# A change to a kernel

A Trainium2 kernel in Tile. Each change is traced through the code before it is run; then its result is given, and at the end why.

## The inputs

From the reference program:

~~~python
D_MODEL = 1024
BATCH = 1
SEQ = 2048
DEPTH = 1
EPS = 1e-6
D_MIX = D_MODEL
POOL_WINDOWS = (2, 4, 8, 16)
POOL_GROUPS = 4
D_POOL = D_MIX // 4
POOL_GROUP_DIM = D_POOL // POOL_GROUPS
D_SSD = D_MIX // 2
SSD_HEAD_DIM = 64
SSD_HEADS = D_SSD // SSD_HEAD_DIM
SSD_GROUPS = 2
SSD_STATE = 128
SSD_CONV = 4
SSD_CHUNK = 128
D_SSD_XBC = D_SSD + 2 * SSD_GROUPS * SSD_STATE
D_MLSTM = D_MIX // 4
MLSTM_HEAD_DIM = 64
MLSTM_HEADS = D_MLSTM // MLSTM_HEAD_DIM
MLSTM_CONV = 4
MLSTM_CHUNK = 128
D_FF = 2816
FFN_CONV = 3
IN_SIZES = (D_POOL, D_SSD, D_SSD_XBC, SSD_HEADS, 2 * D_MLSTM, D_MLSTM, D_MLSTM, MLSTM_HEADS, MLSTM_HEADS)
IN_COLS = D_POOL + D_SSD + D_SSD_XBC + SSD_HEADS + 4 * D_MLSTM + 2 * MLSTM_HEADS
kernel_name = "hybrid_pool_ssd_mlstm_convffn"
_first_inputs = setup_inputs
_narrow_inputs = setup_inputs
~~~

The reference program's inputs, by name, type and shape:

~~~text
x: float32 [1, 2048, 1024]
pre_mix_norm: float32 [1, 1024]
w_in: float32 [1, 1024, 2832]
pool_w: float32 [1, 4, 64, 64]
pool_b: float32 [1, 256]
pool_scale: float32 [1, 256]
ssd_conv_w: float32 [1, 4, 1024]
ssd_conv_b: float32 [1, 1024]
ssd_dt_bias: float32 [1, 8]
ssd_a_log: float32 [1, 8]
ssd_d: float32 [1, 8]
ssd_norm: float32 [1, 512]
mlstm_conv_w: float32 [1, 4, 512]
mlstm_conv_b: float32 [1, 512]
mlstm_i_bias: float32 [1, 4]
mlstm_f_bias: float32 [1, 4]
mlstm_norm: float32 [1, 256]
w_out: float32 [1, 1024, 1024]
post_mix_norm: float32 [1, 1024]
pre_ffn_norm: float32 [1, 1024]
ffn_w_up: float32 [1, 1024, 5632]
ffn_conv_w: float32 [1, 3, 5632]
ffn_conv_b: float32 [1, 5632]
ffn_w_down: float32 [1, 2816, 1024]
post_ffn_norm: float32 [1, 1024]
~~~

## The kernel

This version passes the check below. Parts that the changes do not touch are left out, as marked.

~~~python
from contextlib import ExitStack
import concourse.bass as bass
import concourse.tile as tile
from concourse import mybir
from concourse.masks import make_identity
from concourse._compat import with_exitstack
F32 = mybir.dt.float32
F32R = mybir.dt.float32r
BF16 = mybir.dt.bfloat16
AF = mybir.ActivationFunctionType
ALU = mybir.AluOpType
PSUM = bass.MemoryType.PSUM
P = 128
DM = 1024
SEQ = 2048
TB = 512
NB = SEQ // TB
NCK = TB // P
KT = DM // P
DFF = 2816
NFT = DFF // P
EPS = 1e-6
C_POOL, C_Z, C_X, C_B, C_C, C_DT, C_Q, C_K, C_VO, C_IF = (
    0, 256, 768, 1280, 1536, 1792, 1800, 2056, 2312, 2824)
class Ring:
    def __init__(self, pool, bufs=1, psum=False):
        self.pool, self.bufs, self.psum, self.tags = pool, bufs, psum, {}
    def adopt(self, tag, tiles):
        self.tags[tag] = [tiles, 0, None, None]
    def tile(self, shape, dtype, tag, name=None, bufs=None):
        n = 1
        for d in shape[1:]:
            n *= d
        if tag not in self.tags:
            self.tags[tag] = [[], 0, 512 if self.psum else n, P if self.psum else shape[0]]
        r = self.tags[tag]
        k = len(r[0]) if r[2] is None else bufs or self.bufs
        if len(r[0]) < k:
            r[0].append(self.pool.tile([r[3], r[2]], dtype, tag=f"{tag}_{len(r[0])}",
                                       name=f"{tag}_{len(r[0])}", bufs=1))
        t = r[0][r[1] % k]
        r[1] += 1
        t = t[:shape[0], :n]
        if len(shape) == 3:
            t = t.rearrange("p (a b) -> p a b", a=shape[1])
        elif len(shape) == 4:
            t = t.rearrange("p (a b c) -> p a b c", a=shape[1], b=shape[2])
        return t
# ... lines 49 to 55 left out
):
    nc = tc.nc
    V, S, G, T = nc.vector, nc.scalar, nc.gpsimd, nc.tensor
    x2d, xT2d, out2d = x[0], x_t[0], out[0]
    w_in, w_out, w_up, w_down = w_in[0], w_out[0], ffn_w_up[0], ffn_w_down[0]
    dram = ctx.enter_context(tc.tile_pool(name="dram", bufs=1, space=bass.MemoryType.DRAM))
    mixT_d = [dram.tile([DM, TB], F32, tag=f"mixT{s}", name=f"mixT{s}") for s in range(NB)]
    acs_d = [dram.tile([NCK * 8, P], F32, tag=f"acs{s}", name=f"acs{s}") for s in range(NB)]
    mx_d = [dram.tile([NCK * 4, P], F32, tag=f"mx{s}", name=f"mx{s}") for s in range(NB)]
    x2_d = [dram.tile([TB, DM], F32, tag=f"x2_{s}", name=f"x2_{s}") for s in range(NB)]
    hT_d = [dram.tile([DM, 2 * TB], F32, tag=f"hT{s}", name=f"hT{s}") for s in range(2)]
    T4_d = [dram.tile([512, TB], F32, tag=f"T4_{s}", name=f"T4_{s}") for s in range(2)]
    upS_d = [dram.tile([P, 2048], F32, tag=f"upS{j}", name=f"upS{j}") for j in range(NFT)]
    aop_d = [[dram.tile([P, 2 * TB], F32, tag=f"aop{k}_{i}", name=f"aop{k}_{i}") for i in range(7)]
             for k in range(NFT // 2)]
    c1_d = [dram.tile([P, DM], F32, tag=f"c1_{t}", name=f"c1_{t}") for t in range(8)]
    const = ctx.enter_context(tc.tile_pool(name="const", bufs=1))
    wpool = Ring(ctx.enter_context(tc.tile_pool(name="wpool", bufs=1)))
    shared = ctx.enter_context(tc.tile_pool(name="shared", bufs=1))
    T_mem = [shared.tile([P, 4, 2, TB], F32R, name=f"T{i}") for i in range(2)]
    acc_mem = [shared.tile([P, 4 * DM], F32, name=f"acc{i}") for i in range(2)]
    sh = Ring(shared, 3)
    sb = Ring(shared, 2)
    nw = {}
    for nm in ("post_mix", "pre_ffn"):
        nw[nm] = shared.tile([P, DM], F32, tag=nm, name=nm)
    junk = shared.tile([P, DM], BF16, name="junk")
    sh.adopt("acc", [m[:, i * DM:(i + 1) * DM] for m in acc_mem for i in range(4)])
    psm = Ring(ctx.enter_context(tc.tile_pool(name="psm", bufs=1, space=PSUM)), 4, True)
    pss = Ring(ctx.enter_context(tc.tile_pool(name="pss", bufs=1, space=PSUM)), 4, True)
    ident = const.tile([P, P], F32, name="ident")
    make_identity(nc, ident)
    mhalf = const.tile([P, 4], F32, name="mhalf")
    V.memset(mhalf, -0.5)
    def bc(ap, shape):
        return ap.broadcast_to(shape)
    def load_w(src, a, b, nsplit):
        raw = wpool.tile([P, a, b], F32, tag="wraw", name="wraw", bufs=2)
        nc.sync.dma_start(out=raw, in_=src)
        sp = wpool.tile([P, 2, a, b], F32R, tag="wsp", name="wsp", bufs=nsplit)
        S.copy(out=sp[:, 0], in_=raw)
        V.tensor_tensor(out=sp[:, 1], in0=raw, in1=sp.bitcast(F32)[:, 0], op=ALU.subtract)
        return sp
    def w_cols(w, k0, nk, c0, ncol):
        return w[k0 * P:(k0 + nk) * P, c0:c0 + ncol].rearrange("(k p) c -> p k c", p=P)
    def mm3(acc, lw, lx, first, last, goes_on=False):
        T.matmul(out=acc, lhsT=lw[0], rhs=lx[0], start=first, stop=False, skip_group_check=goes_on)
        T.matmul(out=acc, lhsT=lw[0], rhs=lx[1], start=False, stop=False, skip_group_check=goes_on)
        T.matmul(out=acc, lhsT=lw[1], rhs=lx[0], start=False, stop=last, skip_group_check=goes_on)
    def rstd_from(ss, n, shape, pool, tag, bufs=2):
        ve = pool.tile(shape, F32, tag=tag + "v", name="ve", bufs=bufs)
        V.tensor_scalar(out=ve, in0=ss, scalar1=1.0 / n, scalar2=EPS, op0=ALU.mult, op1=ALU.add)
        G.tensor_tensor(out=ve, in0=ve, in1=mhalf[:, :shape[1]], op=ALU.pow)
        return ve
    def split_transposed(y, dst, tok):
        for hf in range(2):
            ps = pss.tile([P, 4, P], F32, tag="sm", name="ps_tr")
            for j in range(4):
                kt = hf * 4 + j
                T.transpose(out=ps[:, j], in_=y[:, kt * P:(kt + 1) * P], identity=ident)
            d = dst[hf][:, :, :, tok * P:(tok + 1) * P]
            S.copy(out=d[:, :, 0], in_=ps)
            V.tensor_tensor(out=d[:, :, 1], in0=ps, in1=d[:, :, 0].bitcast(F32), op=ALU.subtract)
    with ExitStack() as actx:
        wm = Ring(actx.enter_context(tc.tile_pool(name="wm", bufs=1)), 1)
        sl = Ring(actx.enter_context(tc.tile_pool(name="sl", bufs=1)), 2)
        ac = actx.enter_context(tc.tile_pool(name="ac", bufs=1))
        wk = Ring(None)
        def carve(mem, *parts):
            o = 0
            for tag, n, size in parts:
                wk.tags.setdefault(tag, [[], 0, None, None])[0].extend(
                    mem[:, o + i * size:o + (i + 1) * size] for i in range(n))
                o += n * size
# ... lines 130 to 133 left out
        def load_x(s, ws=None):
            hT = []
            for q in range(4):
                if ws is not None and q % 2 == 0:
                    ws.append(load_w(w_cols(w_in, 2 * q, 4, C_B, 256), 4, 256, 3))
                raw = sh.tile([P, 2, TB], F32, tag="xt", name="xr")
                nc.sync.dma_start(out=raw, in_=xT2d[q * 256:(q + 1) * 256, s * TB:(s + 1) * TB]
                                  .rearrange("(k p) l -> p k l", p=P))
                for k in range(2):
                    kt = 2 * q + k
                    h = wk.tile([P, 2, TB], F32R, tag="hT", name="hT")
# ... lines 145 to 150 left out
        pmr = ac.tile([KT, P], F32, name="pmr")
        nc.sync.dma_start(out=pmr, in_=pre_mix_norm[0].rearrange("(t p) -> t p", p=P))
        pm_ = pss.tile([P, 512], F32, tag="sm", name="pm_")
        T.transpose(out=pm_[:, :KT], in_=pmr, identity=ident[:KT, :KT])
        premix = ac.tile([P, KT], F32, name="premix")
        V.tensor_copy(out=premix, in_=pm_[:, :KT])
        w_first = []
        hT = load_x(0, w_first)
        ones = ac.tile([P, P], F32, name="ones")
        V.memset(ones, 1.0)
        triU = ac.tile([P, P], F32, name="triU")
        G.affine_select(out=triU, in_=ones, pattern=[[1, P]], compare_op=ALU.is_ge, fill=0.0,
                        base=0, channel_multiplier=-1)
# ... lines 164 to 174 left out
        vrow = ac.tile([nrow, P], F32, name="vrow")
# ... lines 176 to 179 left out
        pv = pss.tile([P, 512], F32, tag="sm", name="pv")
        T.transpose(out=pv[:, :nrow], in_=vrow, identity=ident[:nrow, :nrow])
        vcol = ac.tile([P, nrow], F32, name="vcol")
        V.tensor_scalar(out=vcol[:, :66], in0=pv[:, :66], scalar1=0.5, scalar2=None, op0=ALU.mult)
        V.tensor_copy(out=vcol[:, 66:nrow], in_=pv[:, 66:nrow])
        pbs = ac.tile([P, 2], F32, name="pbs")
        V.tensor_tensor(out=pbs, in0=vcol[:, 66:68], in1=vcol[:, 68:70], op=ALU.mult)
        def conv_cols(t):
            if t < 8:
                return [vcol[:, k * 8 + t:k * 8 + t + 1] for k in range(4)], vcol[:, 48 + t:49 + t]
            t -= 8
            return [vcol[:, 32 + k * 4 + t:33 + k * 4 + t] for k in range(4)], vcol[:, 56 + t:57 + t]
        halo = ac.tile([P, 12, 3], F32, name="halo")
        G.memset(halo, 0.0)
        phalo = ac.tile([P, 2, 15], F32, name="phalo")
        G.memset(phalo, 0.0)
        a_bc = ac.tile([P, 8], F32, name="a_bc")
        d_bc = ac.tile([P, 8], F32, name="d_bc")
        gb = ac.tile([P, 16], F32, name="gb")
# ... lines 199 to 203 left out
        S.activation(out=a_bc, in_=a_bc, func=AF.Exp)
        V.tensor_scalar(out=a_bc, in0=a_bc, scalar1=-1.0, scalar2=None, op0=ALU.mult)
        wgr = ac.tile([P, KT, 16], F32, name="wgr")
        nc.gpsimd.dma_start(out=wgr[:, :, 0:8], in_=w_cols(w_in, 0, KT, C_DT, 8))
        nc.gpsimd.dma_start(out=wgr[:, :, 8:16], in_=w_cols(w_in, 0, KT, C_IF, 8))
        wg = ac.tile([P, KT, 32], F32R, name="wg")
        V.tensor_copy(out=wg[:, :, 0:16], in_=wgr)
        V.tensor_tensor(out=wg[:, :, 16:32], in0=wgr, in1=wg.bitcast(F32)[:, :, 0:16], op=ALU.subtract)
        fold = ac.tile([32, 16], F32, name="fold")
        V.tensor_tensor(out=fold, in0=ident[0:32, 0:16], in1=ident[0:32, 16:32], op=ALU.add)
        wbd = ac.tile([P, 2, P], F32, name="wbd")
# ... lines 215 to 218 left out
        icnt = ac.tile([P, 2, 16], F32, name="icnt")
# ... lines 220 to 226 left out
        st = ac.tile([P, 8, 64], F32, name="st")
        G.memset(st, 0.0)
        bd = ac.tile([P, 2, 2, 65], F32, name="bd")
        G.memset(bd, 0.0)
        mcar = ac.tile([P, 4], F32, name="mcar")
        G.memset(mcar, 0.0)
        def row_stats(s):
            ss = sl.tile([P, NCK], F32, tag="nss", name="ss")
            for tok in range(NCK):
                r = s * TB + tok * P
                xt = sh.tile([P, DM], F32, tag="xt", name="xt")
# ... lines 238 to 240 left out
            rsh = sl.tile([P, NCK], F32, tag="rsh", name="rsh")
            V.tensor_scalar(out=rsh, in0=rs, scalar1=0.5, scalar2=None, op0=ALU.mult)
            rb = wk.tile([P, TB], F32, tag="rb", name="rb", bufs=2)
# ... lines 244 to 246 left out
            pr = pss.tile([P, TB], F32, tag="sm", name="pr")
# ... lines 248 to 250 left out
        def hx(hT, kt):
            return hT[kt][:, 0], hT[kt][:, 1]
        def pair_cm(hT, c0):
            ps = [psm.tile([P, TB], F32, tag="mm", name="ps_pair") for _ in range(2)]
            for hf in range(2):
                w = w_first.pop(0) if w_first else load_w(w_cols(w_in, hf * 4, 4, c0, 256), 4, 256, 3)
                for j in range(2):
                    for k in range(4):
                        kt = hf * 4 + k
                        cs = slice(j * P, (j + 1) * P)
                        mm3(ps[j], (w[:, 0, k, cs], w[:, 1, k, cs]), hx(hT, kt), kt == 0, kt == KT - 1)
            return ps
        def cols_tm(hT, c0):
            ps = [psm.tile([P, 512], F32, tag="mm", name="ps_tm") for _ in range(NCK)]
            for q in range(4):
                w = load_w(w_cols(w_in, q * 2, 2, c0, 512), 2, 512, 3)
                for tok in range(NCK):
                    ts_ = slice(tok * P, (tok + 1) * P)
                    for k in range(2):
                        kt = q * 2 + k
                        hi, lo = hx(hT, kt)
                        mm3(ps[tok], (hi[:, ts_], lo[:, ts_]), (w[:, 0, k], w[:, 1, k]), kt == 0, kt == KT - 1)
            return ps
        def conv_silu(ps, rb, t, tag, bufs):
            w, b = conv_cols(t)
            u = wk.tile([P, TB + 15], F32, tag="u", name="u", bufs=3)
# ... lines 277 to 279 left out
            c = wk.tile([P, TB + 15], F32, tag="c", name="c", bufs=3)[:, :TB]
# ... lines 281 to 284 left out
            r = wm.tile([P, TB], F32, tag=tag, name="Pt", bufs=bufs)
# ... lines 286 to 288 left out
        def ck(tl, c):
            return tl[:, c * P:(c + 1) * P]
        def gates_mm(hT):
            pg = psm.tile([P, 512], F32, tag="mm", name="pg")
            for kt in range(KT):
                hi, lo = hx(hT, kt)
                T.matmul(out=pg[:32], lhsT=wg[:, kt], rhs=hi, start=kt == 0, stop=False)
                T.matmul(out=pg[:32], lhsT=wg[:, kt], rhs=lo, start=False, stop=kt == KT - 1)
            gT = wm.tile([32, TB], F32, tag="gT", name="gT", bufs=1)
            S.copy(out=gT, in_=pg[:32])
            return gT
        def gates(s, gT, rs):
            d = {}
            pg = pss.tile([P, NCK, 16], F32, tag="sm", name="pg2")
            for c in range(NCK):
                T.matmul(out=pg[:, c], lhsT=gT[:, c * P:(c + 1) * P], rhs=fold, start=True, stop=True)
            v = sl.tile([P, NCK, 16], F32, tag="gv", name="gv", bufs=1)
# ... lines 306 to 308 left out
            e = sl.tile([P, NCK, 16], F32, tag="ge", name="ge", bufs=1)
            V.scalar_tensor_tensor(out=e, in0=v, scalar=-1.0, in1=v, op0=ALU.mult, op1=ALU.min)
            S.activation(out=e, in_=e, func=AF.Exp)
            z = sl.tile([P, NCK, 16], F32, tag="gz", name="gz", bufs=1)
# ... lines 313 to 315 left out
            z2 = sl.tile([P, NCK, 16], F32, tag="gz2", name="gz2", bufs=1)
            V.tensor_tensor(out=z2, in0=z, in1=z, op=ALU.mult)
            p = sl.tile([P, NCK, 16], F32, tag="gp", name="gp")
# ... lines 319 to 325 left out
            al = sl.tile([P, NCK, 12], F32, tag="al", name="al", bufs=1)
            V.tensor_tensor(out=al[:, :, 0:8], in0=p[:, :, 0:8], in1=bc(a_bc.unsqueeze(1), [P, NCK, 8]), op=ALU.mult)
            V.tensor_scalar(out=al[:, :, 8:12], in0=p[:, :, 12:16], scalar1=-1.0, scalar2=None, op0=ALU.mult)
            pc = pss.tile([P, 2, NCK, 12], F32, tag="sm", name="pc")
            T.matmul(out=pc[:, 0], lhsT=triU, rhs=al, start=True, stop=True)
            T.matmul(out=pc[:, 1], lhsT=ones, rhs=al, start=True, stop=True)
            cs = sl.tile([P, 2, NCK, 12], F32, tag="cs", name="cs", bufs=1)
            V.tensor_copy(out=cs, in_=pc)
            ex = sl.tile([P, 3, NCK, 8], F32, tag="ex", name="ex")
# ... lines 335 to 339 left out
            def to_rows(src, n, dst):
                pr = pss.tile([P, P], F32, tag="sm", name="prow")
                T.transpose(out=pr[:n], in_=src, identity=ident)
                row = sl.tile([32, P], F32, tag="row", name="row", bufs=1)
                V.tensor_copy(out=row[:n], in_=pr[:n])
                nc.gpsimd.dma_start(out=dst, in_=row[:n])
            acc_ = sl.tile([P, 2, NCK, 8], F32, tag="acc_", name="acc_")
# ... lines 347 to 351 left out
            g = sl.tile([P, NCK, 4], F32, tag="g", name="g")
            V.tensor_tensor(out=g, in0=li, in1=b, op=ALU.subtract)
            pt = pss.tile([P, 512], F32, tag="sm", name="pt")
            T.transpose(out=pt[:16, :P], in_=g.rearrange("p c h -> p (c h)"), identity=ident)
            gr = sl.tile([16, P], F32, tag="gr", name="gr", bufs=1)
            V.tensor_copy(out=gr, in_=pt[:16, :P])
            cmr = sl.tile([16, P], F32, tag="cmr", name="cmr", bufs=1)
            V.tensor_tensor_scan(out=cmr, data0=gr, data1=gr, initial=-3.0e38, op0=ALU.max, op1=ALU.max)
            pm = pss.tile([P, 2, NCK, 4], F32, tag="sm", name="pm")
# ... lines 361 to 363 left out
            cm = sl.tile([P, 2, NCK, 4], F32, tag="cm", name="cm")
            V.tensor_copy(out=cm, in_=pm)
            mp = sl.tile([P, NCK, 4], F32, tag="mp", name="mp")
            ml = sl.tile([P, NCK, 4], F32, tag="ml", name="ml")
# ... lines 368 to 372 left out
            mx = sl.tile([P, NCK, 4], F32, tag="mx", name="mx")
            V.tensor_tensor(out=mx, in0=cm[:, 0], in1=mp, op=ALU.max)
            ar = sl.tile([P, 4, NCK, 4], F32, tag="ar", name="ar")
# ... lines 376 to 385 left out
        def ssd_chunk(s, c, d, xc, bcm, ccm):
            m = wk.tile([P, 8, P], F32, tag="ab", name="ab", bufs=2)
# ... lines 388 to 393 left out
            px = pss.tile([P, 8, 64], F32, tag="sm", name="px")
            for t in range(4):
                T.transpose(out=px[:, 2 * t:2 * t + 2].rearrange("p a b -> p (a b)"), in_=ck(xc[t], c), identity=ident)
            xd = wk.tile([P, 8, 64], F32, tag="xd", name="xd", bufs=2)
            V.tensor_tensor(out=xd, in0=px, in1=bc(d["dt"][:, c].unsqueeze(2), [P, 8, 64]), op=ALU.mult)
            yt = wk.tile([P, 8, 64], F32, tag="yt", name="yt", bufs=2)
            V.tensor_tensor(out=yt, in0=px, in1=bc(d_bc.unsqueeze(2), [P, 8, 64]), op=ALU.mult)
            dx = wm.tile([P, 8, 64], F32, tag="dx", name="dx", bufs=1)
            V.tensor_tensor(out=dx, in0=xd, in1=bc(d["dec"][:, c].unsqueeze(2), [P, 8, 64]), op=ALU.mult)
            pb = pss.tile([P, 2, P], F32, tag="sm", name="pb")
            for g in range(2):
                T.transpose(out=pb[:, g], in_=ck(bcm[g], c), identity=ident)
            bt = wm.tile([P, 2, P], F32, tag="bt", name="bt", bufs=2)
            S.copy(out=bt, in_=pb)
            psc = pss.tile([P, 2, P], F32, tag="sm", name="psc")
# ... lines 409 to 413 left out
            py = pss.tile([P, 8, 64], F32, tag="sm", name="py")
            for h in range(8):
                T.matmul(out=py[:, h], lhsT=m[:, h], rhs=xd[:, h], start=True, stop=True)
            po = pss.tile([P, 8, 64], F32, tag="sm", name="po")
# ... lines 418 to 420 left out
            yo = wm.tile([P, 8, 64], F32, tag="yo", name="yo", bufs=1)
            V.tensor_tensor(out=yo, in0=po, in1=bc(d["ea"][:, c].unsqueeze(2), [P, 8, 64]), op=ALU.mult)
            V.tensor_tensor(out=yt, in0=yt, in1=yo, op=ALU.add)
            pst = pss.tile([P, 8, 64], F32, tag="sm", name="pst")
# ... lines 425 to 429 left out
        def ssd_out(s, c, rs, yt, z2):
            yo = wm.tile([P, 8, 64], F32, tag="yo", name="yo", bufs=1)
            ytf = yt.rearrange("p a b -> p (a b)")
            V.scalar_tensor_tensor(out=ytf, in0=ytf, scalar=rs[:, c:c + 1], in1=z2[c], op0=ALU.mult, op1=ALU.mult)
            ss = sl.tile([P, 1], F32, tag="sss", name="ss")
# ... lines 435 to 437 left out
            pz = pss.tile([P, 4, P], F32, tag="sm", name="pz")
            for t in range(4):
                T.transpose(out=pz[:, t], in_=ytf[:, t * P:(t + 1) * P], identity=ident)
            mt = wm.tile([P, 4, P], F32, tag="mt", name="mt", bufs=2)
# ... lines 442 to 444 left out
        def mlstm_chunk(s, c, d, qc, kc, vo):
            v1 = vo[c][:, 0:260].rearrange("p (h e) -> p h e", h=4)
            m = wm.tile([P, 4, P], F32, tag="m", name="m", bufs=2)
# ... lines 448 to 453 left out
            for r in range(2):
                pq = pss.tile([P, 2, P], F32, tag="sm", name="pq")
# ... lines 456 to 460 left out
            pn = pss.tile([P, 4, 65], F32, tag="sm", name="pn")
            for h in range(4):
                T.matmul(out=pn[:, h], lhsT=m[:, h], rhs=v1[:, h], start=True, stop=True)
            pi = pss.tile([P, 4, 65], F32, tag="sm", name="pi")
            for p_ in range(2):
                T.matmul(out=pi[:, 2 * p_:2 * p_ + 2], lhsT=ck(qc[p_], c), rhs=bd[:, p_], start=True, stop=True)
            hn = wm.tile([P, 4, 65], F32, tag="hn", name="hn", bufs=2)
            V.tensor_tensor(out=hn, in0=pi, in1=bc(d["wi"][:, c].unsqueeze(2), [P, 4, 65]), op=ALU.mult)
            V.tensor_tensor(out=hn, in0=hn, in1=pn, op=ALU.add)
            pk = pss.tile([P, 2, P], F32, tag="sm", name="pk")
            for p_ in range(2):
                T.transpose(out=pk[:, p_], in_=ck(kc[p_], c), identity=ident)
            kt_ = wm.tile([P, 2, P], F32, tag="kt", name="kt", bufs=2)
            S.copy(out=kt_, in_=pk)
            kv = wm.tile([P, 4, 65], F32, tag="kv", name="kv", bufs=2)
            V.tensor_tensor(out=kv, in0=v1, in1=bc(d["wk"][:, c].unsqueeze(2), [P, 4, 65]), op=ALU.mult)
            pcs = pss.tile([P, 2, 2, 65], F32, tag="sm", name="pcs")
# ... lines 478 to 486 left out
        def mlstm_out(s, c, d, vo, hn):
            th = vo[c][:, 260:516].rearrange("p (h e) -> p h e", h=4)
            den = sl.tile([P, 4], F32, tag="den", name="den")
# ... lines 490 to 493 left out
            h1 = wm.tile([P, 4, 64], F32, tag="h1", name="h1", bufs=2)
# ... lines 495 to 497 left out
            ss = sl.tile([P, 4], F32, tag="mss", name="ss")
# ... lines 499 to 501 left out
            ph = pss.tile([P, 2, P], F32, tag="sm", name="ph")
            for p_ in range(2):
                T.transpose(out=ph[:, p_], in_=h1[:, 2 * p_:2 * p_ + 2].rearrange("p a b -> p (a b)"), identity=ident)
            mt = wm.tile([P, 2, P], F32, tag="mt2", name="mt2", bufs=2)
# ... lines 506 to 508 left out
        def pool_mix(s, ps, rb):
            for i in range(2):
                L = TB + 15
                u = wk.tile([P, L], F32, tag="u", name="pu", bufs=3)
# ... lines 513 to 515 left out
                pl = wk.tile([P, L], F32, tag="u", name="pl", bufs=3)[:, :TB]
                prev, sh = u, 1
                for g in range(2 * i + 2):
                    w = wk.tile([P, L], F32, tag="c", name="pw", bufs=3)
# ... lines 520 to 528 left out
                pp_ = psm.tile([P, TB], F32, tag="mm", name="ppl")
                T.matmul(out=pp_, lhsT=wbd[:, i], rhs=pl, start=True, stop=True)
                mt = wk.tile([P, L], F32, tag="c", name="mt3", bufs=3)[:, :TB]
# ... lines 532 to 534 left out
        for s in range(NB):
# ... lines 536 to 544 left out
            for c, ps in enumerate(cols_tm(hT, C_Z)):
                z = wm.tile([P, 512], F32, tag="z", name="z", bufs=4)
# ... lines 547 to 560 left out
            for c, ps in enumerate(cols_tm(hT, C_VO)):
                v = wm.tile([P, 516], F32, tag="vo", name="vo", bufs=4)
# ... lines 563 to 577 left out
    with ExitStack() as bctx:
        bm = bctx.enter_context(tc.tile_pool(name="bm", bufs=1))
        NU = 2 * NFT
        NKP = NFT // 2
        fcol = bm.tile([P, 4 * NU], F32, name="fcol")
        fhalo = bm.tile([P, NU, 2], F32, name="fhalo")
        btx = ExitStack()
        bt = btx.enter_context(tc.tile_pool(name="bt", bufs=1))
        T2, T3, T4, T5, T6 = (bt.tile([P, 4, 2, TB], F32R, name=f"T{i}") for i in range(2, 7))
        Tt = T_mem + [T2, T3, T4, T5, T6]
        Lm = bm.tile([P, 2048], F32, name="Lm")
        bsh = Ring(None)
# ... lines 590 to 595 left out
        def proj_tm(lhs, w, k0, nkt, hf):
            ps = [psm.tile([P, 512], F32, tag="mm", name="ps_dn") for _ in range(NCK)]
            for q in range(nkt // 2):
                w_ = load_w(w_cols(w, k0 + 2 * q, 2, hf * 512, 512), 2, 512, 3)
                for tok in range(NCK):
                    ts_ = slice(tok * P, (tok + 1) * P)
                    for k in range(2):
                        i = 2 * q + k
                        hi, lo = lhs(k0 + i)
                        mm3(ps[tok], (hi[:, ts_], lo[:, ts_]), (w_[:, 0, k], w_[:, 1, k]), i == 0, i == nkt - 1)
            return ps
        def rms_scale(t):
            ss = sb.tile([P, 1], F32, tag="ss", name="ss")
            S.activation(out=junk, in_=t, func=AF.Square, accum_out=ss)
            return rstd_from(ss, DM, [P, 1], sb, "n")
        def load_mix(s, mT):
            for q in range(4):
                raw = sh.tile([P, 2, TB], F32, tag="xt", name="mraw")
                nc.sync.dma_start(out=raw, in_=mixT_d[s][q * 256:(q + 1) * 256].rearrange("(k p) l -> p k l", p=P))
                ks = slice((q % 2) * 2, (q % 2) * 2 + 2)
                d = mT[q // 2][:, ks]
                S.copy(out=d[:, :, 0], in_=raw)
                V.tensor_tensor(out=d[:, :, 1], in0=raw, in1=d[:, :, 0].bitcast(F32), op=ALU.subtract)
        def out_proj(mT):
            mo = [sh.tile([P, DM], F32, tag="acc", name="mo") for _ in range(NCK)]
            lhs = lambda kt: (mT[kt // 4][:, kt % 4, 0], mT[kt // 4][:, kt % 4, 1])
            for hf in range(2):
                ps = proj_tm(lhs, w_out, 0, KT, hf)
                for tok in range(NCK):
                    S.copy(out=mo[tok][:, hf * 512:(hf + 1) * 512], in_=ps[tok])
            return mo
        def mid_norm(s, mo):
            ss = sb.tile([P, 2 * NCK], F32, tag="ss4", name="ss4", bufs=1)[:, :NCK]
# ... lines 629 to 634 left out
            for tok in range(NCK + 1):
                if tok < NCK:
                    t = mo[tok]
                    r = s * TB + tok * P
                    xt = sh.tile([P, DM], F32, tag="xt", name="xt")
# ... lines 640 to 645 left out
                if prev:
                    V.scalar_tensor_tensor(out=prev[0], in0=prev[0], scalar=prev[1][:, 0:1], in1=nw["pre_ffn"],
                                           op0=ALU.mult, op1=ALU.mult)
                prev = (t, rs)
        def to_T(s, mo):
            for tok in range(NCK):
                for hf in range(2):
                    y = mo[tok][:, hf * 512:(hf + 1) * 512]
                    ps = pss.tile([P, 4, P], F32, tag="sm", name="ps_tr")
                    for j in range(4):
                        T.transpose(out=ps[:, j], in_=y[:, j * P:(j + 1) * P], identity=ident)
                    y4 = y.rearrange("p (k l) -> p k l", k=4)
                    S.copy(out=y4, in_=ps)
                    c0 = (s % 2) * TB + tok * P
                    nc.gpsimd.dma_start(out=hT_d[s // 2][hf * 512:(hf + 1) * 512, c0:c0 + P]
                                        .rearrange("(k p) l -> p k l", p=P), in_=y4)
        def split(src, hi, lo):
            S.copy(out=hi, in_=src)
            V.tensor_tensor(out=lo, in0=src, in1=hi.bitcast(F32), op=ALU.subtract)
        TI = {"T2": 2, "B11": 3, "T1": 4, "T3": 0, "B21": 1, "T4": 5, "B22": 6}
        def prep_T(sb_, Tt):
            for kt in range(4):
                l1, l2 = Lm[:, 0:1024], Lm[:, 1024:2048]
                nc.sync.dma_start(out=l1, in_=hT_d[sb_][kt * P:(kt + 1) * P])
                nc.sync.dma_start(out=l2, in_=hT_d[sb_][(kt + 4) * P:(kt + 5) * P])
                a_, b_, c_, d_ = l1[:, :512], l1[:, 512:], l2[:, :512], l2[:, 512:]
                put = lambda n, x: split(x, Tt[TI[n]][:, kt, 0], Tt[TI[n]][:, kt, 1])
                put("B11", a_)
                V.tensor_tensor(out=a_, in0=b_, in1=a_, op=ALU.subtract)
                put("T1", a_)
                V.tensor_tensor(out=b_, in0=d_, in1=b_, op=ALU.subtract)
                put("T3", b_)
                put("B21", c_)
                V.tensor_tensor(out=a_, in0=d_, in1=a_, op=ALU.subtract)
                put("T2", a_)
                V.tensor_tensor(out=c_, in0=c_, in1=a_, op=ALU.subtract)
                nc.gpsimd.dma_start(out=T4_d[sb_][kt * P:(kt + 1) * P], in_=c_)
        def prep_T_last(sb_, Tt):
            for n, src in (("T4", T4_d[sb_]), ("B22", hT_d[sb_][512:1024, 512:1024])):
                t = Tt[TI[n]]
                nc.sync.dma_start(out=t[:, :, 1].bitcast(F32), in_=src.rearrange("(k p) l -> p k l", p=P))
                for h in range(2):
                    d = t[:, 2 * h:2 * h + 2]
                    S.copy(out=d[:, :, 0], in_=d[:, :, 1].bitcast(F32))
                    V.tensor_tensor(out=d[:, :, 1], in0=d[:, :, 1].bitcast(F32), in1=d[:, :, 0].bitcast(F32),
                                    op=ALU.subtract)
        UP = [("S2", "T2", "B"), ("A11", "B11", "A"), ("S1", "T1", "C"), ("S3", "T3", "B"),
              ("A12", "B21", "A"), ("A22", "T4", "D"), ("S4", "B22", "C")]
        US = {"S2": 0, "S1": 1, "S3": 2, "S4": 3}
        def up_operands(S_):
            pend = []
            for j in range(NFT):
                if S_ == 0:
                    g = wr.tile([P, 8, P], F32, tag="raw", name="g")
                    nc.sync.dma_start(out=g, in_=w_cols(w_up, 0, KT, j * P, P))
                    v = wr.tile([P, 8, P], F32, tag="raw", name="v")
                    nc.sync.dma_start(out=v, in_=w_cols(w_up, 0, KT, (NFT + j) * P, P))
                    f = lambda x: x.rearrange("p k c -> p (k c)")
                    o = {"A11": f(g[:, 0:4]), "A12": f(g[:, 4:8]), "S1": f(v[:, 0:4]), "A22": f(v[:, 4:8])}
                    for n in ("S3", "S2", "S4"):
                        o[n] = bsh.tile([P, 512], F32, tag="s", name="s")
                    G.tensor_tensor(out=o["S3"], in0=o["A11"], in1=o["S1"], op=ALU.subtract)
                    G.tensor_tensor(out=o["S1"], in0=o["S1"], in1=o["A22"], op=ALU.add)
                    G.tensor_tensor(out=o["S2"], in0=o["S1"], in1=o["A11"], op=ALU.subtract)
                    G.tensor_tensor(out=o["S4"], in0=o["A12"], in1=o["S2"], op=ALU.subtract)
                    for n in ("S2", "S1", "S3", "S4"):
                        nc.gpsimd.dma_start(out=upS_d[j][:, US[n] * 512:(US[n] + 1) * 512], in_=o[n])
                    for n, _, _ in UP:
                        w = wr.tile([P, 2, 512], F32R, tag="wu", name="wu")
                        split(o[n], w[:, 0], w[:, 1])
                        yield w
                else:
                    for n, _, _ in UP:
                        if not pend:
                            raw = wr.tile([P, 2, 512], F32, tag="raw", name="wraw2")
                        r = raw[:, len(pend)]
                        if n in US:
                            nc.sync.dma_start(out=r, in_=upS_d[j][:, US[n] * 512:(US[n] + 1) * 512])
                        else:
                            k0 = 0 if n == "A11" else 4
                            c0 = (NFT + j if n == "A22" else j) * P
                            nc.sync.dma_start(out=r.rearrange("p (k c) -> p k c", k=4), in_=w_cols(w_up, k0, 4, c0, P))
                        pend.append(r)
                        if len(pend) == 2:
                            w = wr.tile([P, 2, 2, 512], F32R, tag="wsp", name="wu")
                            split(raw, w[:, 0], w[:, 1])
                            yield w[:, :, 0]
                            yield w[:, :, 1]
                            pend = []
        def up(S_, Tt, between):
            ops = up_operands(S_)
            ahead = []
            a_e = None
            for j in range(NFT):
                bank = {}
                e = {}
                ug, uv = (bsh.tile([P, 2 * TB + 2], F32, tag="u", name="u") for _ in range(2))
                n1, n2 = slice(2, TB + 2), slice(TB + 2, 2 * TB + 2)
                for n, tn, b in UP:
                    w = next(ops)
                    new = b not in bank
                    if new:
                        r = psm if b in "AB" else pss
                        bank[b] = r.tile([P, TB], F32, tag="mm" if b in "AB" else "sm", name="ps_up")
                    ps, x = bank[b], Tt[TI[tn]]
                    for k in range(4):
                        ks = slice(k * P, (k + 1) * P)
                        mm3(ps, (w[:, 0, ks], w[:, 1, ks]), (x[:, k, 0], x[:, k, 1]), new and k == 0, k == 3, not new)
                    if n in ("S2", "A11"):
                        e[n] = bsh.tile([P, TB], F32, tag="e", name="e")
# ... lines 756 to 758 left out
                    if n == "S3":
                        e["S3"] = bsh.tile([P, TB], F32, tag="e", name="e")
                        V.tensor_tensor(out=e["S3"], in0=e["A11"], in1=ps, op=ALU.add)
                        V.tensor_tensor(out=uv[:, n2], in0=e["S3"], in1=bank["C"], op=ALU.add)
                    if n == "A12":
                        S.copy(out=ug[:, n1], in_=ps)
                    if n == "A22":
                        V.tensor_tensor(out=uv[:, n1], in0=e["S3"], in1=ps, op=ALU.add)
                    if n == "S4":
                        V.tensor_tensor(out=ug[:, n2], in0=e["S2"], in1=ps, op=ALU.add)
                if j == 0 and between:
                    between()
                cs = []
                for t, u, tag in ((j, ug, "cg"), (NFT + j, uv, "cv")):
                    G.tensor_copy(out=u[:, 0:2], in_=fhalo[:, t])
                    if S_ == 0:
                        G.tensor_copy(out=fhalo[:, t], in_=u[:, 2 * TB:2 * TB + 2])
                    c = bsh.tile([P, 2 * TB], F32, tag=tag, name="c")
                    S.activation(out=c, in_=u[:, 2:], func=AF.Identity, scale=fcol[:, 88 + t:89 + t],
                                 bias=fcol[:, 132 + t:133 + t])
                    for k in (1, 0):
                        V.scalar_tensor_tensor(out=c, in0=u[:, k:k + 2 * TB], scalar=fcol[:, k * NU + t:k * NU + t + 1],
                                               in1=c, op0=ALU.mult, op1=ALU.add)
                    if t == j:
                        S.activation(out=c, in_=c, func=AF.Gelu_apprx_tanh)
                    cs.append(c)
                a = cs[0]
                V.tensor_tensor(out=a, in0=a, in1=cs[1], op=ALU.mult)
                kp = j // 2
                if S_ == 0:
                    nc.gpsimd.dma_start(out=aop_d[kp][j % 2], in_=a)
                    continue
                if j % 2 == 0:
                    a_e = a
                    continue
                x21, x22 = a_e, a
                x11, x12, t3 = (bsh.tile([P, 2 * TB], F32, tag="at", name="at") for _ in range(3))
                nc.sync.dma_start(out=x11, in_=aop_d[kp][0])
                nc.sync.dma_start(out=x12, in_=aop_d[kp][1])
                V.tensor_tensor(out=t3, in0=x11, in1=x21, op=ALU.subtract)
                V.tensor_tensor(out=x21, in0=x21, in1=x22, op=ALU.add)
                V.tensor_tensor(out=x11, in0=x21, in1=x11, op=ALU.subtract)
                V.tensor_tensor(out=x12, in0=x12, in1=x11, op=ALU.subtract)
                for i, x_ in ((4, t3), (2, x21), (3, x11), (5, x12), (6, x22)):
                    nc.gpsimd.dma_start(out=aop_d[kp][i], in_=x_)
        def finish(s, tok, t):
            xt = sh.tile([P, DM], F32, tag="xt", name="xt")
            nc.sync.dma_start(out=xt, in_=x2_d[s][tok * P:(tok + 1) * P])
            rs = rms_scale(t)
            V.tensor_tensor(out=t, in0=t, in1=nw["post_ffn"], op=ALU.mult)
            V.scalar_tensor_tensor(out=t, in0=t, scalar=rs[:, 0:1], in1=xt, op0=ALU.mult, op1=ALU.add)
            r = s * TB + tok * P
            nc.sync.dma_start(out=out2d[r:r + P], in_=t)
        yv = w_down.rearrange("(k two p) c -> two p k c", two=2, p=P)
        h0, h1 = slice(0, 512), slice(512, DM)
        NT = 2 * NCK
        def product(au, ai, wload, ps, new, also=None):
            for u in range((NKP + 1) // 2):
                n = min(2, NKP - 2 * u)
                w = wr.tile([P, 2, 2, 512], F32R, tag="wsp", name="wd")[:, :, :n]
                split(wload(u, n), w[:, 0], w[:, 1])
                for i in range(n):
                    kp = 2 * u + i
                    ua = bsh.tile([P, 2, 2 * TB], F32R, tag=au, name="ua")
                    nc.sync.dma_start(out=ua[:, 1].bitcast(F32), in_=aop_d[kp][ai])
                    split(ua[:, 1].bitcast(F32), ua[:, 0], ua[:, 1])
                    for t in range(NT):
                        ts_ = slice(t * P, (t + 1) * P)
                        mm3(ps[t], (ua[:, 0, ts_], ua[:, 1, ts_]), (w[:, 0, i], w[:, 1, i]),
                            new and kp == 0, kp == NKP - 1, not new)
                    if also:
                        also(kp)
        def raw_w(n):
            return wr.tile([P, 2, 512], F32, tag="rawd", name="yraw")[:, :n]
        def w_quarter(two, cols, r=None):
            def load(u, n):
                r_ = raw_w(n)
                nc.sync.dma_start(out=r_, in_=yv[two][:, 2 * u:2 * u + n, cols])
                return r_
            return load
        def banks():
            return [r.tile([P, 512], F32, tag="mm" if r is psm else "sm", name="ps_d") for r in (psm, pss)
                    for _ in range(NCK)]
        def down_first(between):
            N = [sh.tile([P, DM], F32, tag="acc", name="n11") for _ in range(NT)]
            ps = banks()
            product("au4", 0, w_quarter(0, h0), ps, True)
            for t in range(NT):
                S.copy(out=N[t][:, h0], in_=ps[t])
            between()
            product("au4", 1, w_quarter(1, h0), ps, False)
            for t in range(NT):
                S.copy(out=N[t][:, h1], in_=ps[t])
                nc.sync.dma_start(out=c1_d[t], in_=N[t])
        def finish(tile_, left, right):
            xt = sh.tile([P, DM], F32, tag="xt", name="xt")
            r = tile_ * P
            nc.sync.dma_start(out=xt, in_=x2_d[r // TB][r % TB:r % TB + P])
            ss = sb.tile([P, 2], F32, tag="ss2", name="ss2")
            for i, t in enumerate((left, right)):
                S.activation(out=junk[:, :512], in_=t, func=AF.Square, accum_out=ss[:, i:i + 1])
            V.tensor_tensor(out=ss[:, 0:1], in0=ss[:, 0:1], in1=ss[:, 1:2], op=ALU.add)
            rs = rstd_from(ss[:, 0:1], DM, [P, 1], sb, "n")
            for c, t in ((h0, left), (h1, right)):
                V.scalar_tensor_tensor(out=t, in0=t, scalar=rs[:, 0:1], in1=nw["post_ffn"][:, c],
                                       op0=ALU.mult, op1=ALU.mult)
                V.tensor_tensor(out=xt[:, c], in0=t, in1=xt[:, c], op=ALU.add)
            nc.sync.dma_start(out=out2d[r:r + P], in_=xt)
        def down_rest():
            c21 = [acc_mem[0][:, t * 512:(t + 1) * 512] for t in range(NT)]
            c22 = [acc_mem[1][:, t * 512:(t + 1) * 512] for t in range(NT)]
            be = bctx.enter_context(tc.tile_pool(name="be", bufs=1))
            t1m, b12m = (be.tile([P, NKP, 512], F32, name=n) for n in ("t1m", "b12m"))
            c12m = be.tile([P, NT, 512], F32, name="c12m")
            c12 = [c12m[:, t] for t in range(NT)]
            bsh.adopt("au6", [t.rearrange("p a b c -> p (a b c)")[:, h * 2048:(h + 1) * 2048] for t in T_mem
                              for h in range(2)] + [be.tile([P, 2048], F32R, name=f"au{i}") for i in range(2)])
            t1 = lambda u, n: t1m[:, 2 * u:2 * u + n]
            b12 = lambda u, n: b12m[:, 2 * u:2 * u + n]
            def diff(o, x0, x1):
                V.tensor_tensor(out=o, in0=x0, in1=x1, op=ALU.subtract)
                return o
            def w_T1(u, n):
                r_ = w_quarter(0, h0)(u, n)
                nc.sync.dma_start(out=b12(u, n), in_=yv[0][:, 2 * u:2 * u + n, h1])
                return diff(t1(u, n), b12(u, n), r_)
            def w_T2(u, n):
                return diff(t1(u, n), w_quarter(1, h1)(u, n), t1(u, n))
            def w_T3(u, n):
                r_ = w_quarter(1, h1)(u, n)
                return diff(r_, r_, b12(u, n))
            def w_T4(u, n):
                r_ = w_quarter(1, h0)(u, n)
                return diff(r_, r_, t1(u, n))
            for t in range(NT):
                nc.sync.dma_start(out=c21[t], in_=c1_d[t][:, h0])
            ps = banks()
            product("au6", 2, w_T1, ps, True)
# ... lines 897 to 905 left out
            def finish_first(t):
                if t < NT:
                    c11 = bsh.tile([P, 512], F32, tag="s", name="c11")
                    nc.sync.dma_start(out=c11, in_=c1_d[t][:, h1])
                    finish(t, c11, c12[t])
# ... lines 911 to 925 left out
        for r0, n, src in ((0, 88, fw[0:88]), (88, 44, fw[88:132]),
# ... lines 927 to 929 left out
            pv = pss.tile([P, 512], F32, tag="sm", name="pv")
# ... lines 931 to 953 left out
        def after_first():
            to_T(3, mos[3])
            nc.gpsimd.dma_start(out=nw["post_ffn"], in_=post_ffn_norm[0].partition_broadcast(P))
# ... lines 957 to 962 left out
_INS = ["x", "x_t", "pre_mix_norm", "w_in", "pool_w", "pool_b", "pool_scale", "ssd_conv_w", "ssd_conv_b",
# ... lines 964 to 966 left out
_OUTS = [((1, SEQ, DM), "float32")]
def kernel(**inputs):
# ... lines 969 to 976 left out
    for name in _INS:
        a = _np.ascontiguousarray(inputs[name])
        arrays[f"in_{name}_dram"] = a
        args.append(nc.dram_tensor(f"in_{name}_dram", a.shape, _mybir.dt.from_np(a.dtype), kind="ExternalInput").ap())
    for i, (shape, dtype) in enumerate(_OUTS):
        dt = _mybir.dt.from_np(_np.dtype(dtype))
        args.append(nc.dram_tensor(f"out_{i}_dram", shape, dt, kind="ExternalOutput").ap())
# ... lines 984 to 989 left out
~~~

## The check

Each version is built for the chip and then run in the instruction-level simulator with its race detector on. The run must end, and the outputs must be finite and agree with the reference within bounds. A version can fail by a data race, a semaphore race, a deadlock, NaN or inf, wrong values, a read of memory that it has not written, or a refusal by the build. The simulator fills memory that was never written with NaN and refuses most reads of bytes that still belong to an earlier tile. Tile gives a tile its slot at its first write; tiles of one tag take their slots in the order in which the code first writes them, while other ready work may be reordered; a deadlock over slots is found when the kernel is built.

## Change 1, to the kernel above

~~~diff
--- before.py
+++ after.py
@@ -734,14 +734,52 @@
                             pend = []
         def up(S_, Tt, between):
             ops = up_operands(S_)
-            ahead = []
-            a_e = None
+            even = [None]
+            def conv(j, ug, uv):
+                cs = []
+                for t, u, tag in ((j, ug, "cg"), (NFT + j, uv, "cv")):
+                    G.tensor_copy(out=u[:, 0:2], in_=fhalo[:, t])
+                    if S_ == 0:
+                        G.tensor_copy(out=fhalo[:, t], in_=u[:, 2 * TB:2 * TB + 2])
+                    c = bsh.tile([P, 2 * TB], F32, tag=tag, name="c")
+                    S.activation(out=c, in_=u[:, 2:], func=AF.Identity, scale=fcol[:, 88 + t:89 + t],
+                                 bias=fcol[:, 132 + t:133 + t])
+                    for k in (1, 0):
+                        V.scalar_tensor_tensor(out=c, in0=u[:, k:k + 2 * TB], scalar=fcol[:, k * NU + t:k * NU + t + 1],
+                                               in1=c, op0=ALU.mult, op1=ALU.add)
+                    if t == j:
+                        S.activation(out=c, in_=c, func=AF.Gelu_apprx_tanh)
+                    cs.append(c)
+                a = cs[0]
+                V.tensor_tensor(out=a, in0=a, in1=cs[1], op=ALU.mult)
+                kp = j // 2
+                if S_ == 0:
+                    nc.gpsimd.dma_start(out=aop_d[kp][j % 2], in_=a)
+                    return
+                if j % 2 == 0:
+                    even[0] = a
+                    return
+                x21, x22 = even[0], a
+                x11, x12, t3 = (bsh.tile([P, 2 * TB], F32, tag="at", name="at") for _ in range(3))
+                nc.sync.dma_start(out=x11, in_=aop_d[kp][0])
+                nc.sync.dma_start(out=x12, in_=aop_d[kp][1])
+                V.tensor_tensor(out=t3, in0=x11, in1=x21, op=ALU.subtract)
+                V.tensor_tensor(out=x21, in0=x21, in1=x22, op=ALU.add)
+                V.tensor_tensor(out=x11, in0=x21, in1=x11, op=ALU.subtract)
+                V.tensor_tensor(out=x12, in0=x12, in1=x11, op=ALU.subtract)
+                for i, x_ in ((4, t3), (2, x21), (3, x11), (5, x12), (6, x22)):
+                    nc.gpsimd.dma_start(out=aop_d[kp][i], in_=x_)
+            todo = None
             for j in range(NFT):
                 bank = {}
                 e = {}
                 ug, uv = (bsh.tile([P, 2 * TB + 2], F32, tag="u", name="u") for _ in range(2))
                 n1, n2 = slice(2, TB + 2), slice(TB + 2, 2 * TB + 2)
-                for n, tn, b in UP:
+                for i, (n, tn, b) in enumerate(UP):
+                    if i == 2 and todo:
+                        if j == 1 and between:
+                            between()
+                        conv(*todo)
                     w = next(ops)
                     new = b not in bank
                     if new:
@@ -766,49 +804,8 @@
                         V.tensor_tensor(out=uv[:, n1], in0=e["S3"], in1=ps, op=ALU.add)
                     if n == "S4":
                         V.tensor_tensor(out=ug[:, n2], in0=e["S2"], in1=ps, op=ALU.add)
-                if j == 0 and between:
-                    between()
-                cs = []
-                for t, u, tag in ((j, ug, "cg"), (NFT + j, uv, "cv")):
-                    G.tensor_copy(out=u[:, 0:2], in_=fhalo[:, t])
-                    if S_ == 0:
-                        G.tensor_copy(out=fhalo[:, t], in_=u[:, 2 * TB:2 * TB + 2])
-                    c = bsh.tile([P, 2 * TB], F32, tag=tag, name="c")
-                    S.activation(out=c, in_=u[:, 2:], func=AF.Identity, scale=fcol[:, 88 + t:89 + t],
-                                 bias=fcol[:, 132 + t:133 + t])
-                    for k in (1, 0):
-                        V.scalar_tensor_tensor(out=c, in0=u[:, k:k + 2 * TB], scalar=fcol[:, k * NU + t:k * NU + t + 1],
-                                               in1=c, op0=ALU.mult, op1=ALU.add)
-                    if t == j:
-                        S.activation(out=c, in_=c, func=AF.Gelu_apprx_tanh)
-                    cs.append(c)
-                a = cs[0]
-                V.tensor_tensor(out=a, in0=a, in1=cs[1], op=ALU.mult)
-                kp = j // 2
-                if S_ == 0:
-                    nc.gpsimd.dma_start(out=aop_d[kp][j % 2], in_=a)
-                    continue
-                if j % 2 == 0:
-                    a_e = a
-                    continue
-                x21, x22 = a_e, a
-                x11, x12, t3 = (bsh.tile([P, 2 * TB], F32, tag="at", name="at") for _ in range(3))
-                nc.sync.dma_start(out=x11, in_=aop_d[kp][0])
-                nc.sync.dma_start(out=x12, in_=aop_d[kp][1])
-                V.tensor_tensor(out=t3, in0=x11, in1=x21, op=ALU.subtract)
-                V.tensor_tensor(out=x21, in0=x21, in1=x22, op=ALU.add)
-                V.tensor_tensor(out=x11, in0=x21, in1=x11, op=ALU.subtract)
-                V.tensor_tensor(out=x12, in0=x12, in1=x11, op=ALU.subtract)
-                for i, x_ in ((4, t3), (2, x21), (3, x11), (5, x12), (6, x22)):
-                    nc.gpsimd.dma_start(out=aop_d[kp][i], in_=x_)
-        def finish(s, tok, t):
-            xt = sh.tile([P, DM], F32, tag="xt", name="xt")
-            nc.sync.dma_start(out=xt, in_=x2_d[s][tok * P:(tok + 1) * P])
-            rs = rms_scale(t)
-            V.tensor_tensor(out=t, in0=t, in1=nw["post_ffn"], op=ALU.mult)
-            V.scalar_tensor_tensor(out=t, in0=t, scalar=rs[:, 0:1], in1=xt, op0=ALU.mult, op1=ALU.add)
-            r = s * TB + tok * P
-            nc.sync.dma_start(out=out2d[r:r + P], in_=t)
+                todo = (j, ug, uv)
+            conv(*todo)
         yv = w_down.rearrange("(k two p) c -> two p k c", two=2, p=P)
         h0, h1 = slice(0, 512), slice(512, DM)
         NT = 2 * NCK
~~~

### Trace

1. Hunks in order.
 - (a) `ahead` and `a_e` go, and `even = [None]` comes in. The tail of the loop body becomes `conv(j, ug, uv)`, touching tags cg, cv and at, plus `fhalo`, `fcol` and `aop_d`.
 - (b) `todo = None` is new, and the inner loop gains an index `i`. At `i == 2` it calls `between()` (only when j is 1) and then `conv(*todo)` for the previous j.
 - (c) The old tail goes, as does the first `finish(s, tok, t)`. `todo = (j, ug, uv)` ends each trip, and `conv(*todo)` runs after the loop.
 No shape, bank count or tag size is altered.

2. Trip order by hand, with NFT = 22.
 - j=0: `todo` is None, so all seven products run with no conv; `todo = (0, ug0, uv0)`.
 - j=1: S2 and A11, then `between()`, `conv(0)`, then S1, S3, A12, A22, S4.
 - j=12: S2 and A11 of 12, conv(11), then the rest.
 - j=21: conv(20) at index 2; after the loop, conv(21).
 Each j from 0 to 21 is convolved once, in ascending order. `between` fires once, since j passes 1 once and `todo` is a non-empty tuple by then.

3. Are `ug`, `uv` of j-1 overwritten before conv(j-1) reads them? The number of slots of tag "u" is set in lines 590 to 595, which are left out, so the worst case is two slots: trip j then gets the same bytes. `bsh.tile` only returns a view and writes nothing. The printed writes of trip j into u are `V.tensor_tensor(out=uv[:, n2], ...)` at S3 (index 3), `S.copy(out=ug[:, n1], in_=ps)` at A12 (index 4), A22 at index 5 and S4 at index 6. conv(j-1) is emitted at index 2, before all four. Its reads `u[:, 2:]` and `u[:, k:k + 2 * TB]` therefore precede the overwrites in the code, and Tile records the write-after-read. Two slots suffice.

4. Lines 756 to 758 come below `if n in ("S2", "A11")` and act only at indexes 0 and 1. Could they write u? They are not printed. The printed lines account for the four halves: uv n2 at S3, ug n1 at A12, uv n1 at A22, ug n2 at S4. n1 is 2..513 and n2 is 514..1025, so both buffers are covered in full, which leaves no half for the unseen lines to fill.

5. PSUM under `between`. `to_T` takes 4 × 2 = 8 tiles of `pss`, tag "sm", a ring of four, so it walks the ring twice. Which banks hold live sums at index 2 of j=1? UP starts with B and A, and `r = psm if b in "AB" else pss` puts both in "mm". C is first taken at index 2, but `if i == 2 and todo` stands before `w = next(ops)` and before `bank[b] = r.tile(...)`. C and D of j=1 do not exist yet.
 C and D of j=0 had their last reads at S4 and A22 of j=0, earlier in the code. Eight tiles leave the ring index congruent to where it was. No live sum is hit; one step later, C would have been.

6. Accumulation groups. B of j=1 has had S2 with start on its first matmul; S3 adds to it with `new` False at index 3. The transposes in between go to "sm" tiles, each padded to 512 fp32, a whole bank. The Trainium skill's PSUM page says a first matmul clears bits over its own 2 KiB bank only, so B and A in other banks keep their bits. conv uses no TensorE instruction at all.

7. Does delaying `between` leave something unwritten, or overwrite something it needs? Printed, it does `to_T(3, mos[3])` and loads `post_ffn`; it writes `hT_d[1]`, which up(0) does not read. `mos[3]` lives in `acc_mem`.
 Between j=0 and its new place there are now the operands of j=1: three more "s" tiles, two "e" tiles and weight tiles. If those tags were carved from the `acc_mem` half of `mos[3]`, its data would be lost. The carving is left out, so the page cannot exclude it, and nothing printed points to it: the printed uses of `acc_mem` are the "acc" adoption and c21, c22 in `down_rest`.

8. Likewise for `e`: e["S2"] and e["A11"] of j are now live while conv(j-1) writes cg, cv and at. conv asks for no "e" tile, so the e ring advances by three a trip as before. Would "at" share bytes with "e"? That too rests on left-out lines; distinct tags with shared bytes are not shown for these.

9. Rings cg, cv, at: conv calls come in the old relative order, one cg and one cv each, three at on odd j with S_ = 1. `even[0] = a` from even j is read in the next conv, one cg allocation later, just as `a_e` was. `even` is a list in the scope of `up`, so the assignment inside conv persists. `return` replaces `continue`, with nothing after it to skip.

10. fhalo: for each t, conv first copies `fhalo[:, t]` into u, then with S_ = 0 saves `u[:, 2 * TB:2 * TB + 2]`. Those columns, 1024 and 1025, are written by n2. The trailing conv(21) is in up(0) before it returns, so up(1) finds all 44 columns saved; likewise `aop_d[kp][0]` and `[1]` are written for kp 0..10 before up(1) loads them.

11. Names: conv's own `i`, `t`, `u`, `k` are local, so the outer `i` of `enumerate` is unharmed. The removed `finish` has three parameters; the printed call is `finish(t, c11, c12[t])`, which fits the later definition. `ahead` has no printed use.

12. Could queue order close a cycle? conv(j-1) depends on S4 and A22 of j-1, all earlier in code. Instructions of trip j after index 2 depend on conv(j-1) only through u. Every edge points forward in the code, and the rings use one permanent tile per slot, so no slot release is awaited. No semaphore is hand-written. Engines and operands are those of the old tail.

13. Weighing: the riskiest new accesses are conv(j-1) reading u after trip j has its views, closed by `if n == "S3"` being the first write, and `to_T` in mid-trip, closed by the call standing ahead of bank C's allocation. What stays open is the unseen carving of `bsh`. The forecast is a pass.

Verdict before the run: it passes the check (chance of passing: 86 in 100).

### Result

The version passed the check.

## Why change 1 passed

A near version produced NaN or inf:

~~~text
NonfiniteError: aop2_0_113 has 131072 nan elements, 100%
~~~

From that version to this one:

~~~diff
--- before.py
+++ after.py
@@ -735,5 +735,4 @@
         def up(S_, Tt, between):
             ops = up_operands(S_)
-            ahead = []
             even = [None]
             def conv(j, ug, uv):
@@ -771,12 +770,4 @@
                 for i, x_ in ((4, t3), (2, x21), (3, x11), (5, x12), (6, x22)):
                     nc.gpsimd.dma_start(out=aop_d[kp][i], in_=x_)
-        def finish(s, tok, t):
-            xt = sh.tile([P, DM], F32, tag="xt", name="xt")
-            nc.sync.dma_start(out=xt, in_=x2_d[s][tok * P:(tok + 1) * P])
-            rs = rms_scale(t)
-            V.tensor_tensor(out=t, in0=t, in1=nw["post_ffn"], op=ALU.mult)
-            V.scalar_tensor_tensor(out=t, in0=t, scalar=rs[:, 0:1], in1=xt, op0=ALU.mult, op1=ALU.add)
-            r = s * TB + tok * P
-            nc.sync.dma_start(out=out2d[r:r + P], in_=t)
             todo = None
             for j in range(NFT):
~~~

The change passes because the loop that drives `conv` is still inside `up`. It could most easily have broken at the removed `def finish(s, tok, t):`. In the near version that definition, indented like `def up`, stands between `conv` and `todo = None`. By Python's indentation it ends `up`, and the loop over `NFT`, `todo` and the last `conv(*todo)` become the tail of this `finish`. The later `def finish(tile_, left, right):` rebinds the name, so that body is never reached through it. `up` then only creates a generator that never starts and defines `conv`, which is never called.

The message fits. `aop2_0` is `aop_d[2][0]`, [128, 1024], and 128 × 1024 = 131072 elements, all NaN: DRAM that was never written, its only writer being `nc.gpsimd.dma_start(out=aop_d[kp][j % 2], in_=a)` inside `conv`. Removing `finish` returns the loop to `up`. In the kernel before the change, `finish` stood after the whole loop and did no harm. The deciding rule comes from the code (Python scoping); NaN in unwritten memory is the checker's rule.

Within the loop, the call at `i == 2` precedes the first printed write to the next `ug`/`uv` at S3 and the first take of bank C.

On a chip. No chip run of this version is shown, and a pass in the simulator leaves that open.

The trace in hindsight. Steps 3 and 5 closed the in-loop risks; step 2 ran the loop as part of `up` but never tested which function owns it, and step 11 saw in `finish` only its parameters.

Step 4, "both buffers are covered in full", is false: n1 and n2 cover 1024 of 1026 columns, and columns 0 and 1 come from the `fhalo` copy in `conv`. Step 9, "with nothing after it to skip", is false: the returns skip the three `at` tiles, two loads and five stores, as `continue` did.

Steps 7 and 8 rest on the left-out carving; steps 5 and 7 also guess that `after_first` is the `between` of the first `up`. The pass settles, for this build and simulator, that the unseen carving did not break the moved calls.

To carry over. When a loop tail is moved into a nested function, check by indentation which function owns the statements that follow every `def` in between, and whether that function is still called.
